# A change to a kernel

A Trainium2 kernel in Tile. Each change is traced through the code before it is run; then its result is given, and at the end why.

## The inputs

From the reference program:

~~~python
D_MODEL = 1024
BATCH = 1
SEQ = 512
DEPTH = 2
RG_WIDTH = D_MODEL // 2
RG_BLOCKS = 8
RG_BLOCK = RG_WIDTH // RG_BLOCKS
CONV_WIDTH = 4
RG_C = 8.0
GLA_HEADS = 4
GLA_VDIM = D_MODEL // 2
GLA_KDIM = GLA_VDIM // 2
GLA_HK = GLA_KDIM // GLA_HEADS
GLA_HV = GLA_VDIM // GLA_HEADS
GLA_LOWRANK = 16
GLA_GATE_TAU = 16.0
GLA_CHUNK = 64
EVEN_IN = 2 * RG_WIDTH + 2 * GLA_KDIM + 2 * GLA_VDIM + GLA_LOWRANK
MIX_WIDTH = RG_WIDTH + GLA_VDIM
FOX_HEADS = 16
FOX_HD = D_MODEL // FOX_HEADS
FOX_BLOCK = 128
ODD_IN = 4 * D_MODEL + FOX_HEADS
D_FF = 4 * D_MODEL
N_EVEN = (DEPTH + 1) // 2
N_ODD = DEPTH // 2
ALPHA = (2 * DEPTH) ** 0.25
BETA = (8 * DEPTH) ** -0.25
LN_EPS = 1e-5
RMS_EPS = 1e-6
kernel_name = "hybrid_rglru_gla_fox_deepnorm_adaln"
~~~

The reference program's inputs, by name, type and shape:

~~~text
x: float32 [1, 512, 1024]
c: float32 [1, 1024]
ada_w: float32 [2, 2, 1024, 3072]
ada_b: float32 [2, 2, 3072]
ln_g: float32 [2, 2, 1024]
ln_b: float32 [2, 2, 1024]
ev_w_in: float32 [1, 1024, 2576]
ev_conv_w: float32 [1, 4, 512]
ev_conv_b: float32 [1, 512]
ev_rg_wa: float32 [1, 8, 64, 64]
ev_rg_ba: float32 [1, 512]
ev_rg_wx: float32 [1, 8, 64, 64]
ev_rg_bx: float32 [1, 512]
ev_rg_lam: float32 [1, 512]
ev_gla_w_up: float32 [1, 16, 256]
ev_gla_b_up: float32 [1, 256]
ev_gla_norm_g: float32 [1, 512]
ev_w_out: float32 [1, 1024, 1024]
od_w_in: float32 [1, 1024, 4112]
od_b_f: float32 [1, 16]
od_q_norm_g: float32 [1, 64]
od_k_norm_g: float32 [1, 64]
od_w_out: float32 [1, 1024, 1024]
mlp_w1: float32 [2, 1024, 4096]
mlp_b1: float32 [2, 4096]
mlp_w2: float32 [2, 4096, 1024]
mlp_b2: float32 [2, 1024]
~~~

## The kernel

This version passes the check below. Parts that the changes do not touch are left out, as marked.

~~~python
import math
from contextlib import ExitStack
import concourse.bass as bass
import concourse.tile as tile
from concourse import mybir
from concourse.masks import make_identity
F32 = mybir.dt.float32
F32R = mybir.dt.float32r
BF16 = mybir.dt.bfloat16
I32 = mybir.dt.int32
AF = mybir.ActivationFunctionType
ALU = mybir.AluOpType
AX = mybir.AxisListType
PSUM = bass.MemoryType.PSUM
DRAM = bass.MemoryType.DRAM
P = 128
D = 1024
S = 512
NT = S // P
KC = D // P
DFF = 4096
ALPHA = (2 * 2) ** 0.25
LN_EPS = 1e-5
RMS_EPS = 1e-6
RSQRT_MAGIC = float(0x5F3759DF)
GK = 0.7978845608028654
GC = 0.044715
NEG = -3.0e38
W_BUFS = 4
WS_BUFS = 2
S2_BUFS = 42
PRED = mybir.dt.uint32
class InOrder:
    def __init__(self, tc, engine, dma=False):
        self._tc, self._engine, self._last, self._dma, self.on = tc, engine, None, dma, False
    def __getattr__(self, name):
        f = getattr(self._engine, name)
        def call(*a, **k):
            x = f(*a, **k)
            if (name == "dma_start") == self._dma:
                if self.on and self._last is not None:
                    self._tc.add_manual_dep(x.ins, self._last.ins.name, mybir.DependencyInfo(
                        mybir.DependencyClass.NoSync, mybir.DependencyReason.DATA), reason="program order")
                self._last = x
            return x
        return call
class Engines:
    def __init__(self, tc):
        nc = tc.nc
        self.sync = InOrder(tc, nc.sync, True)
        self.tensor, self.vector, self.scalar, self.gpsimd = [
            InOrder(tc, e) for e in (nc.tensor, nc.vector, nc.scalar, nc.gpsimd)]
    def order(self, which):
        for c, e in zip("tvsgy", (self.tensor, self.vector, self.scalar, self.gpsimd, self.sync)):
            e.on = c in which
class Trunk:
    def __init__(self, ctx, tc, ins, out):
# ... lines 58 to 60 left out
        pool = lambda name, bufs, **k: ctx.enter_context(tc.tile_pool(name=name, bufs=bufs, **k))
# ... lines 62 to 71 left out
    def ps(self, name="ps"):
        return self.psum.tile([P, 512], F32, tag="ps", name=name)
    def s2(self, name, dtype=F32):
        return self.sp.tile([P, S], dtype, tag="s2", name=name)
    def u8(self, name, dtype=F32R, shape=(4, S)):
        return self.up.tile([P, *shape], dtype, tag="u8", name=name)
    def setup(self):
        nc, i, c = self.nc, self.i, self.const
        self.ident = c.tile([P, P], F32, name="ident")
        make_identity(self.tc.nc, self.ident)
        self.ones = c.tile([P, P], F32, name="ones")
        nc.vector.memset(self.ones, 1.0)
        self.ones_r = c.tile([P, P], F32R, name="ones_r")
        nc.vector.tensor_copy(self.ones_r, self.ones)
        crow = c.tile([KC, P], F32, name="crow")
# ... lines 87 to 91 left out
        craw = c.tile([P, KC], F32, name="craw")
        nc.vector.tensor_copy(craw, pc[:, :KC])
        th = c.tile([P, KC], F32, name="cth")
        nc.scalar.activation(th, craw, AF.Tanh, scale=0.5)
        nc.vector.tensor_scalar(th, th, 0.5, 0.5, op0=ALU.mult, op1=ALU.add)
        self.cs = c.tile([P, KC], F32, name="cs")
        nc.vector.tensor_tensor(self.cs, th, craw, op=ALU.mult)
        self.shift, self.scale1 = {}, {}
        for n in range(4):
            self.shift[n] = c.tile([P, KC], F32, name=f"shift{n}")
            self.scale1[n] = c.tile([P, KC], F32, name=f"scale{n}")
        self.mod_d = {n: self.dram.tile([1, 2 * D], F32, name=f"modd{n}") for n in range(1, 4)}
        self.gate_d = {n: self.dram.tile([1, D], F32, name=f"gated{n}") for n in range(4)}
    def ada_bias(self):
        nc, i, c = self.nc, self.i, self.const
        raw = self.braw
        pt = self.ps()
        nc.tensor.transpose(pt[:, :96], raw[:96], self.ident[:96, :96])
        self.colB = c.tile([P, 96], F32, name="colB")
        nc.vector.tensor_copy(self.colB, pt[:, :96])
    def param_loads(self):
        nc, i = self.nc, self.i
        v = lambda a, s: a.rearrange(s, p=P)
        self.rawR, self.rawA = self.s2("rawR")[:, :P], self.s2("rawA")[:, :P]
        nc.gpsimd.memset(self.rawR, 0.0)
        r, L = 0, []
        load = lambda dst, src: L.append(lambda: nc.sync.dma_start(dst, src))
        for k, src in (
            (16, v(i["ev_conv_w"], "e j (c p) -> (e j c) p")),
# ... lines 121 to 137 left out
    def params(self):
        nc, c = self.nc, self.const
        pt = self.ps()
        nc.tensor.transpose(pt[:, :P], self.rawR, self.ident)
        nc.tensor.transpose(pt[:, P:2 * P], self.rawA, self.ident)
        self.colR = c.tile([P, 41], F32, name="colR")
        nc.vector.tensor_copy(self.colR, pt[:, :41])
        self.colA = c.tile([P, P], F32, name="colA")
        nc.vector.tensor_copy(self.colA, pt[:, P:2 * P])
        self.qg8 = c.tile([P, 1], F32, name="qg8")
        nc.vector.tensor_scalar(self.qg8, self.colR[:, 38:39], 0.125, None, op0=ALU.mult)
        self.hng = c.tile([P, 4], F32, name="hng")
        nc.vector.tensor_scalar(self.hng, self.colR[:, 34:38], 0.5, None, op0=ALU.mult)
        self.hba = c.tile([P, 4], F32, name="hba")
        nc.vector.tensor_scalar(self.hba, self.colR[:, 24:28], 0.5, None, op0=ALU.mult)
    def rg_decay(self):
        nc, c = self.nc, self.const
        lam = self.colR[:, 28:32]
        ab, e, s, s2, acc = [c.tile([P, 4], F32, name=f"lam{k}") for k in range(5)]
# ... lines 157 to 170 left out
        self.c8 = c.tile([P, 8], F32, name="c8")
# ... lines 172 to 176 left out
        tiles = {}
        def load(p):
            if p < len(pieces):
                n, cb, r2 = pieces[p]
                w = self.i["ada_w"][n // 2, n % 2]
                tiles[p] = []
                for q in range(2):
                    st = self.s2(f"ast{n}_{cb}_{r2}_{q}")
                    r = 2 * r2 + q
                    nc.sync.dma_start(st, w[r * P:r * P + P, cb * 512:cb * 512 + 512])
                    tiles[p].append(st)
        def halves(acc):
            hi, lo = self.s2("acch", F32R), self.s2("accl", F32R)
            nc.scalar.copy(hi, acc)
            nc.vector.tensor_tensor(lo, acc, hi.bitcast(F32), op=ALU.subtract)
            return hi, lo
# ... lines 193 to 238 left out
    def tick(self, k=1):
        for _ in range(k):
            for a in self.ada:
                next(a, None)
    def step(self, k=1):
        for _ in range(k):
            if self.later:
                self.later.pop(0)()
    def bc(self, src, name):
        t = []
        for h in range(2):
            x = self.s2(f"{name}_{h}")
            self.nc.sync.dma_start(x, src[:, h * 512:h * 512 + 512].broadcast_to([P, 512]))
            t.append(x)
        return t
    def plan_weights(self):
        i = self.i
        L = []
# ... lines 257 to 259 left out
        def out(w, n):
            for h in range(2):
                for b in range(2):
                    L.append(("half", w, h, b, n))
        def mlp(l):
            w1, w2 = i["mlp_w1"][l], i["mlp_w2"][l]
            up = lambda b: [("ch", w1, b * 512, 256), ("ch", w1, b * 512 + 256, 256)]
            dn = lambda b: [("rows", w2, b * 512, 2 * l + 1), ("rows", w2, b * 512 + 256, 2 * l + 1)]
            L.extend(up(0))
            for b in range(1, 8):
                L.extend(up(b) + dn(b - 1))
            L.extend(dn(7))
        self.wsmall = set()
        def alternate(n0):
            for q in range(n0, len(L)):
                if (q - n0) // 2 % 2:
                    self.wsmall.add(q)
# ... lines 277 to 280 left out
        win = i["od_w_in"][0]
        tok = lambda m, j: ("tok", win, m * D + j * 256)
        L += [tok(0, 0), tok(1, 0), tok(2, 0)]
        for j in range(1, 4):
# ... lines 285 to 292 left out
    def w_dma(self):
# ... lines 294 to 303 left out
        st = self.wp.tile([P, *shape], F32, tag="ws", bufs=WS_BUFS, name="ws")
# ... lines 305 to 307 left out
    def split(self, src, cols, small, eng=None):
# ... lines 309 to 312 left out
        for q in range(n):
# ... lines 314 to 319 left out
            else:
                hi, lo = [self.wp.tile([P, *shape], F32R, tag=x, name=x) for x in ("wh", "wl")]
# ... lines 322 to 326 left out
    def w_pre(self, eng=None):
        nc = self.nc
        if self.n_split >= len(self.wlist):
            return
        while self.n_dma < min(self.n_split + WS_BUFS, len(self.wlist)):
            self.w_dma()
        d = self.wlist[self.n_split]
        st = self.wstage.pop(self.n_split)
        kind = d[0]
        small = self.n_split in self.wsmall
        if kind == "ch":
            r = [self.split(st[:, :, m * P:m * P + P], P, small, eng) for m in range(d[3] // P)]
        elif kind == "tok":
            r = [x for h in range(2) for x in self.split(st[:, 4 * h:4 * h + 4, :], 256, small, eng)]
        elif kind == "half":
            g = self.gates[d[4]][d[2]]
            r = []
            for a in range(2):
                for k in range(2 * a, 2 * a + 2):
                    e = nc.vector if d[4] == 2 and k >= 0 else nc.gpsimd
                    e.tensor_tensor(st[:, k, :], st[:, k, :], g, op=ALU.mult)
                r += self.split(st[:, 2 * a:2 * a + 2, :], 512, small, eng)
        else:
            g = self.gates[d[3]]
            r = []
            for k in range(2):
                for h in range(2):
                    s = st[:, k, h * 512:h * 512 + 512]
                    nc.gpsimd.tensor_tensor(s, s, g[h], op=ALU.mult)
                r.append(self.split(st[:, k:k + 1], 512, small, eng))
        self.wready[self.n_split] = r
        self.n_split += 1
    def w_take(self):
        while self.n_split <= self.n_take:
            self.w_pre()
        r = self.wready.pop(self.n_take)
        self.n_take += 1
        return r
    def mm3(self, ps, terms, first=True, last=True):
        nc = self.nc
        n = len(terms)
        for k, (lh, ll, rh, rl) in enumerate(terms):
            nc.tensor.matmul(ps, lh, rh, start=(first and k == 0), stop=False)
            nc.tensor.matmul(ps, lh, rl, start=False, stop=False)
            nc.tensor.matmul(ps, ll, rh, start=False, stop=(last and k == n - 1))
    def uk(self, k, t0=0, t1=S):
        return (self.uh[k // 4][:, k % 4, t0:t1], self.ul[k // 4][:, k % 4, t0:t1])
    def proj_ch(self, ps, w, t0=0, t1=S):
        self.mm3(ps, [w[k] + self.uk(k, t0, t1) for k in range(KC)])
    def proj_late(self, ps, w, t0, t1):
        nc = self.nc
        for k in range(KC):
            u = self.uk(k, t0, t1)[0]
            nc.tensor.matmul(ps, w[k][0], u, start=(k == 0), stop=False)
            nc.tensor.matmul(ps, w[k][1], u, start=False, stop=False)
        for k in range(KC):
            nc.tensor.matmul(ps, w[k][0], self.uk(k, t0, t1)[1], start=False, stop=(k == KC - 1))
    def proj_tok(self, ps, w, t):
        self.mm3(ps, [self.uk(k, t * P, t * P + P) + w[k] for k in range(KC)])
    def new_u(self):
        self.uh = [self.u8(f"uh{k}") for k in range(2)]
        self.ul = [self.u8(f"ul{k}") for k in range(2)]
    def rsqrt(self, v, n):
        nc = self.nc
        sh = self.tiny.tile([P, n], I32, tag=f"rs_s{n}", name="rs_s")
        nc.vector.tensor_scalar(sh, v.bitcast(I32), 1, None, op0=ALU.logical_shift_right)
        yi = self.tiny.tile([P, n], I32, tag=f"rs_i{n}", name="rs_i")
        nc.vector.tensor_scalar(yi, sh, -1.0, RSQRT_MAGIC - 2.0 ** 31, op0=ALU.mult, op1=ALU.add)
        hv = self.tiny.tile([P, n], F32, tag=f"rs_h{n}", name="rs_h")
        nc.vector.tensor_scalar(hv, v, 0.5, None, op0=ALU.mult)
        y = self.tiny.tile([P, n], F32, tag=f"rs_y{n}", name="rs_y")
        t = self.tiny.tile([P, n], F32, tag=f"rs_t{n}", name="rs_t")
        cur = yi.bitcast(F32)
        for _ in range(3):
# ... lines 401 to 408 left out
    def stats(self, z):
        nc = self.nc
        st = self.tiny.tile([P, 2, 6], F32, tag="st", name="st")
        for h in range(2):
            nc.vector.bn_stats(st[:, h], z[h])
        mv = self.tiny.tile([P, 2], F32, tag="mv", name="mv")
        nc.vector.bn_aggr(mv, st)
        ve = self.tiny.tile([P, 1], F32, tag="ve", name="ve")
        nc.vector.tensor_scalar(ve, mv[:, 1:2], LN_EPS, None, op0=ALU.add)
        return mv[:, 0:1], self.rsqrt(ve, 1)
    def normalize(self, z):
        nc = self.nc
        mu, r = self.stats(z)
        nc.vector.tensor_scalar(z[0], z[0], mu, r, op0=ALU.subtract, op1=ALU.mult)
        nc.vector.tensor_scalar(z[1], z[1], mu, r, op0=ALU.subtract, op1=ALU.mult)
# ... lines 424 to 427 left out
            pt = self.ps("pt")
# ... lines 429 to 442 left out
    def mod_load(self, n):
        self.mod_rows = self.s2(f"modr{n}")[:16, :P]
        self.nc.sync.dma_start(self.mod_rows, self.mod_d[n].rearrange("o (r p) -> (o r) p", p=P))
    def fold(self, n):
        nc = self.nc
        pt = self.ps("pmod")
# ... lines 449 to 452 left out
        G = self.tiny.tile([P, KC], F32, tag="G", bufs=2, name="G")
        B = self.tiny.tile([P, KC], F32, tag="B", bufs=2, name="B")
# ... lines 455 to 460 left out
    def residual_rows(self, n, b2=None, gate=None):
        nc, i = self.nc, self.i
        l, s = (n - 1) // 2, (n - 1) % 2
        A = self.bc(i["ln_g"][l, s:s + 1, :], f"rA{n}")
        B = self.bc(i["ln_b"][l, s:s + 1, :], f"rB{n}")
# ... lines 466 to 468 left out
        if b2 is not None:
            T = self.bc(b2, f"rT{n}")
# ... lines 471 to 474 left out
    def residuals(self, n, X, b2=None, gate=None):
        nc = self.nc
        rows = []
        def some(t, h):
            if not rows:
                rows.extend(self.residual_rows(n, b2, gate))
            nc.gpsimd.tensor_tensor(X[t][h], X[t][h], rows[0][h], op=ALU.mult)
            nc.gpsimd.tensor_tensor(X[t][h], X[t][h], rows[1][h], op=ALU.add)
        self.later += [lambda t=t, h=h: some(t, h) for t in range(NT) for h in range(2)]
    def load_x(self, src):
        X = [[self.s2(f"X{t}_{h}") for h in range(2)] for t in range(NT)]
        for h in range(2):
            for t in range(NT):
                self.nc.sync.dma_start(X[t][h], src[t * P:t * P + P, h * 512:h * 512 + 512])
        return X
    def start(self):
# ... lines 491 to 498 left out
        def load(kc):
# ... lines 500 to 505 left out
            if kc % 2 == 0:
                wst = self.wp.tile([P, 2, 640], F32, tag="ws", bufs=WS_BUFS, name="ws")
# ... lines 508 to 524 left out
        def modulate(kc):
            xs = st[kc][1]
            pt = self.ps("pt")
# ... lines 528 to 531 left out
            for z in range(2):
                nc.tensor.matmul(pc[:, 2 * z:2 * z + 2], ma[:, 0, z], self.ones[:, 0:2], start=True, stop=True)
            nc.vector.tensor_tensor(self.shift[0][:, kc:kc + 1], pc[:, 0:1], self.colB[:, kc:kc + 1], op=ALU.add)
            nc.vector.tensor_scalar(self.scale1[0][:, kc:kc + 1], pc[:, 2:3], self.colB[:, 8 + kc:9 + kc], 1.0,
# ... lines 536 to 544 left out
        def split(kc):
            wst = st[kc][2]
            hi = self.wp.tile([P, 640], F32R, tag="wh", name="wh")
            nc.scalar.copy(hi, wst[:, kc % 2])
            lo = self.wp.tile([P, 640], F32R, tag="wl", name="wl")
            nc.gpsimd.tensor_tensor(lo, wst[:, kc % 2], hi.bitcast(F32), op=ALU.subtract)
            hl[kc] = (hi, lo)
# ... lines 552 to 569 left out
        wz = self.const.tile([P, KC, 16], F32, name="wz")
# ... lines 571 to 577 left out
        wzs = self.const.tile([P, KC, 32], F32R, name="wzs")
        nc.vector.tensor_copy(wzs[:, :, 0:16], wz)
        nc.vector.tensor_tensor(wzs[:, :, 16:32], wz, wzs[:, :, 0:16].bitcast(F32), op=ALU.subtract)
        for kc in range(KC):
            if kc + 3 < KC:
                load(kc + 3)
            if kc == 0:
                loads = self.param_loads()
            for f in loads[3 * kc:3 * kc + 3]:
                f()
            if kc == KC - 2:
                self.w_dma()
            gemm(kc, 0)
            if kc + 1 < KC:
                modulate(kc + 1)
            if kc + 2 < KC:
                sums(kc + 2)
            gemm(kc, 1)
        nc.order("tsv")
        self.w_pre()
        nc.order("")
        self.params()
        self.rg_decay()
        return acc_ps, pz
    def even(self):
        nc, tc, i, s2 = self.nc, self.tc, self.i, self.s2
        acc_ps, pz = self.start()
        self.ada = [self.ada_steps([(0, 4)] + [(1, b) for b in (0, 1, 4)], "g", False),
                    self.ada_steps([(0, 5)] + [(1, b) for b in (2, 3, 5)], "v", False)]
        wup = s2("wup")[:32, 0:256]
        for h in range(2):
            nc.sync.dma_start(wup[16 * h:16 * h + 16, :], i["ev_gla_w_up"][0])
        EA, EB, VV, SS = [self.u8(x, F32) for x in ("EA", "EB", "VV", "SS")]
        WG = [EB[:, 2 + m].rearrange("p (q f) -> p q f", q=4) for m in range(2)]
        for m, nm in enumerate(("ev_rg_wa", "ev_rg_wx")):
            src = i[nm][0].rearrange("(q two) a b -> two a q b", two=2)
            nc.gpsimd.memset(WG[m], 0.0)
            for h in range(2):
                nc.sync.dma_start(WG[m][h * 64:h * 64 + 64, :, h * 64:h * 64 + 64], src[h])
        rmask = s2("rmask")
        nc.gpsimd.memset(rmask, 1.0)
        nc.gpsimd.memset(rmask.rearrange("p (n t) -> p n t", t=64)[:, :, 0:1], 0.0)
        cm = self.const.tile([P, P], PRED, name="cm")
        cf = s2("cf")[:, 0:P]
        nc.gpsimd.memset(cf, 1.0)
        nc.gpsimd.affine_select(out=cf, in_=cf, pattern=[[1, P]], compare_op=ALU.is_ge,
                                fill=0.0, base=0, channel_multiplier=-1)
        nc.gpsimd.memset(cf[0:64, 64:128], 0.0)
        cmb = cm.rearrange("p (o t) -> p o t", o=1).broadcast_to([P, 2, P])
        zs = s2("zs")
        nc.scalar.copy(zs[:32], pz[:32])
        E1, E2, E3, dec = [], [], [], []
        def decays():
            py = self.ps("py"), self.ps("py")
            y, ay = [s2("y"), s2("y")], [s2("ay"), s2("ay")]
            for m in range(2):
                nc.tensor.matmul(py[m], wup[:, m * P:m * P + P], zs[:32], start=True, stop=True)
            nc.order("s")
            for m in range(2):
                nc.scalar.activation(y[m], py[m], AF.Identity, bias=self.colR[:, 32 + m:33 + m])
                nc.scalar.activation(ay[m], py[m], AF.Abs, bias=self.colR[:, 32 + m:33 + m])
            for m in range(2):
                nc.scalar.activation(ay[m], ay[m], AF.Exp, scale=-1.0)
            for m in range(2):
                nc.scalar.activation(ay[m], ay[m], AF.Ln, bias=1.0)
            nc.order("")
            for m in range(2):
                sf = s2("s")
                s = sf.rearrange("p (n t) -> p n t", t=64)
                nc.vector.scalar_tensor_tensor(y[m], y[m], 0.0, ay[m], op0=ALU.min, op1=ALU.subtract)
                nc.vector.tensor_tensor_scan(sf, rmask, y[m], 0.0, op0=ALU.mult, op1=ALU.add)
                e1, e2, e3f = EA[:, m], EA[:, 2 + m], EB[:, m]
                e3 = e3f.rearrange("p (n t) -> p n t", t=64)
                nc.gpsimd.tensor_tensor(e3, s[:, :, 63:64].broadcast_to([P, 8, 64]), s, op=ALU.subtract)
                nc.scalar.activation(e1, sf, AF.Exp, scale=1.0 / 16.0)
                nc.scalar.activation(e2, sf, AF.Exp, scale=-1.0 / 16.0)
                dd = self.const.tile([P, 8], F32, name=f"dec{m}")
                nc.scalar.activation(dd, s[:, :, 63], AF.Exp, scale=1.0 / 16.0)
                nc.scalar.activation(e3f, e3f, AF.Exp, scale=1.0 / 16.0)
                E1.append(e1)
                E2.append(e2)
                E3.append(e3f)
                dec.append(dd)
        XC, RA, RB, RX = [], [], [], []
        def conv(ch):
            xc, pt = s2("xc"), acc_ps[ch]
            cw = lambda j: self.colR[:, 4 * j + ch:4 * j + ch + 1]
            nc.scalar.activation(xc, pt, AF.Identity, scale=cw(3), bias=self.colR[:, 16 + ch:17 + ch])
            for j in range(3):
                d = 3 - j
                nc.vector.scalar_tensor_tensor(xc[:, d:], pt[:, 0:S - d], cw(j), xc[:, d:],
                                               op0=ALU.mult, op1=ALU.add)
            XC.append(xc)
        def rg_gates(ch):
            xc = XC[ch]
            pa, px = self.ps("pa"), self.ps("px")
            nc.tensor.matmul(pa, WG[0][:, ch, :], xc, start=True, stop=True)
            nc.tensor.matmul(px, WG[1][:, ch, :], xc, start=True, stop=True)
            r, ti, T, a2 = s2("rr"), s2("ti"), s2("T"), s2("a2")
            RA.append(s2("RA"))
            RB.append(s2("RB"))
            RX.append(xc)
            ab = s2("ab")
            nc.scalar.activation(ab, pa, AF.Abs, bias=self.colR[:, 20 + ch:21 + ch])
            nc.vector.tensor_scalar(r, pa, self.colR[:, 20 + ch:21 + ch], 0.0, op0=ALU.add, op1=ALU.min)
            nc.scalar.activation(ab, ab, AF.Tanh, scale=0.5)
            nc.scalar.activation(r, r, AF.Exp)
            nc.scalar.activation(ti, px, AF.Tanh, scale=0.5, bias=self.hba[:, ch:ch + 1])
            nc.vector.scalar_tensor_tensor(r, ab, 1.0, r, op0=ALU.add, op1=ALU.mult)
            nc.vector.scalar_tensor_tensor(RX[ch], ti, 1.0, xc, op0=ALU.add, op1=ALU.mult)
            nc.scalar.activation(RA[ch], r, AF.Exp, scale=self.c8[:, ch:ch + 1])
            nc.scalar.activation(T, r, AF.Tanh, scale=self.c8[:, 4 + ch:5 + ch])
            nc.gpsimd.tensor_tensor(a2, RA[ch], RA[ch], op=ALU.mult)
            nc.vector.scalar_tensor_tensor(RB[ch], a2, 1.0, T, op0=ALU.add, op1=ALU.mult)
        gel = []
        def gelu(pt):
            y2, g = s2("y2"), s2("gel")
            nc.scalar.activation(y2, pt, AF.Square)
            nc.gpsimd.tensor_scalar(y2, y2, GC, 1.0, op0=ALU.mult, op1=ALU.add)
            nc.vector.tensor_tensor(y2, y2, pt, op=ALU.mult)
            nc.scalar.activation(y2, y2, AF.Tanh, scale=GK)
            nc.vector.scalar_tensor_tensor(g, y2, 1.0, pt, op0=ALU.add, op1=ALU.mult)
            gel.append(g)
        qd, kd, ke = [], [], []
        w = self.w_take()
        pq = [self.ps("pq") for _ in range(2)]
        self.proj_ch(pq[0], w[0])
        decays()
        conv(0)
        nc.vector.tensor_copy(cm, cf)
        self.w_pre()
        self.proj_ch(pq[1], w[1])
        conv(1)
        self.tick()
        for m in range(2):
            qd.append(s2(f"qd{m}"))
            nc.vector.scalar_tensor_tensor(qd[m], pq[m], 0.125, E1[m], op0=ALU.mult, op1=ALU.mult)
        w = self.w_take()
        for m in range(2):
            pt = self.ps("pk")
            self.proj_ch(pt, w[m])
            if m == 0:
                self.w_pre()
            conv(2 + m)
            kd.append(s2(f"kd{m}"))
            ke.append(s2(f"ke{m}"))
            nc.vector.tensor_tensor(kd[m], pt, E2[m], op=ALU.mult)
            nc.vector.tensor_tensor(ke[m], pt, E3[m], op=ALU.mult)
            self.tick()
        gelu(acc_ps[4])
        V = [VV[:, t] for t in range(NT)]
        KE, kts = [], []
        def ke_t(t):
            pt = self.ps("pke")
            for m in range(2):
                nc.tensor.transpose(pt[:, m * P:m * P + P], ke[m][:, t * P:t * P + P], self.ident)
            if t % 2 == 0:
                kts.append(s2(f"ket{t}"))
            kt = kts[-1][:, (t % 2) * 256:(t % 2) * 256 + 256]
            nc.scalar.copy(kt, pt[:, 0:256])
            KE.append(kt)
        AT, on = {}, {}
        AT2 = [s2(f"at{t}") for t in range(NT)]
        for t in range(NT):
            nc.gpsimd.memset(AT2[t], 0.0)
        def scores(t):
            at2 = AT2[t]
            for par in range(2):
                d0 = par * 64
                pa = self.ps("pat")
                for m in range(2):
                    nc.tensor.matmul(pa[:, m * P:m * P + P], kd[m][d0:d0 + 64, t * P:t * P + P],
                                     qd[m][d0:d0 + 64, t * P:t * P + P], start=True, stop=True)
                at = at2[:, par * 256:par * 256 + 256].rearrange("p (m t) -> p m t", m=2)
                nc.vector.copy_predicated(at, cmb, pa[:, 0:256].rearrange("p (m t) -> p m t", m=2))
                AT[t, par] = at
        for w2 in range(2):
            w = self.w_take()
            for t in range(NT):
                pt = self.ps("pv")
                self.proj_tok(pt[:, 0:256], w, t)
                if t == 0:
                    self.w_pre()
                nc.scalar.copy(V[t][:, w2 * 256:w2 * 256 + 256], pt[:, 0:256])
                if t == 1:
                    rg_gates(w2)
                self.tick()
                if w2 == 0:
                    ke_t(t)
                else:
                    scores(t)
        sg = []
        def silu(w):
            pt = self.ps("pg")
            self.proj_ch(pt, w)
            tg, g = s2("tg"), s2("sg")
            nc.scalar.activation(tg, pt, AF.Tanh, scale=0.5)
            nc.vector.scalar_tensor_tensor(g, tg, 1.0, pt, op0=ALU.add, op1=ALU.mult)
            sg.append(g)
        ST = [SS[:, n // 2, (n % 2) * 256:(n % 2) * 256 + 256].rearrange("p (m v) -> p m v", m=2) for n in range(8)]
        nc.gpsimd.memset(ST[0], 0.0)
        def state(n):
            t, r0 = n // 2, (n % 2) * 64
            pt = self.ps("pkv")
            for h in range(4):
                m, d0 = h // 2, (h % 2) * 64
                nc.tensor.matmul(pt[d0:d0 + 64, m * P:m * P + P], KE[t][r0:r0 + 64, h * 64:h * 64 + 64],
                                 V[t][r0:r0 + 64, h * P:h * P + P], start=True, stop=True)
            for m in range(2):
                nc.vector.scalar_tensor_tensor(ST[n + 1][:, m], ST[n][:, m], dec[m][:, n:n + 1],
                                               pt[:, m * P:m * P + P], op0=ALU.mult, op1=ALU.add)
        def outs(t):
            on[t] = s2("ot")
            pos = []
            for par in range(2):
                d0, at = par * 64, AT.pop((t, par))
                po = self.ps("po")
                for m in range(2):
                    h = 2 * m + par
                    nc.tensor.matmul(po[:, m * P:m * P + P], at[:, m, :], V[t][:, h * P:h * P + P],
                                     start=True, stop=False)
                    for hf in range(2):
                        n = 2 * t + hf
                        nc.tensor.matmul(po[hf * 64:hf * 64 + 64, m * P:m * P + P],
                                         qd[m][d0:d0 + 64, n * 64:n * 64 + 64], ST[n][d0:d0 + 64, m, :],
                                         start=False, stop=True)
                pos.append(po)
            sq = s2("sq")
            for par in range(2):
                half = slice(par * 256, par * 256 + 256)
                nc.scalar.copy(on[t][:, half], pos[par][:, 0:256])
                nc.scalar.activation(sq[:, half], pos[par][:, 0:256], AF.Square)
            nc.vector.tensor_reduce(ss[:, 4 * (t % 2):4 * (t % 2) + 4], sq.rearrange("p (h v) -> p h v", h=4),
                                    op=ALU.add, axis=AX.X)
        def norms(t0):
            nc.vector.tensor_scalar(ss, ss, 1.0 / 128.0, RMS_EPS, op0=ALU.mult, op1=ALU.add)
            r = self.rsqrt(ss, 8)
            for q in range(2):
                x = on[t0 + q].rearrange("p (h v) -> p h v", h=4)
                rb = r[:, 4 * q:4 * q + 4].rearrange("p (h o) -> p h o", o=1).broadcast_to([P, 4, P])
                nc.vector.tensor_tensor(x, x, rb, op=ALU.mult)
        mixh = [self.u8(f"mh{k}") for k in range(2)]
        mixl = [self.u8(f"ml{k}") for k in range(2)]
        def put(k, f):
            nc.scalar.copy(mixh[k // 4][:, k % 4], f)
            nc.vector.tensor_tensor(mixl[k // 4][:, k % 4], f, mixh[k // 4][:, k % 4].bitcast(F32), op=ALU.subtract)
        def rg_put(ch):
            f = s2("rgo")
            nc.vector.scalar_tensor_tensor(f, RB[ch], 0.5, gel[ch], op0=ALU.mult, op1=ALU.mult)
            put(ch, f)
        w = self.w_take()
        silu(w[0])
        rg_gates(2)
        self.tick()
        for n in range(4):
            state(n)
        self.w_pre()
        silu(w[1])
        rg_gates(3)
        self.tick()
        for n in range(4, 7):
            state(n)
        w = self.w_take()
        silu(w[0])
        self.w_pre()
        nc.order("s")
        for ch in range(4):
            nc.scalar.activation(RB[ch], RB[ch], AF.Sqrt, scale=0.25)
        nc.order("")
        for ch in range(4):
            nc.gpsimd.tensor_tensor(RX[ch], RX[ch], RB[ch], op=ALU.mult)
        ss = self.tiny.tile([P, 8], F32, tag="ss8", name="ss")
        outs(0)
        outs(1)
        norms(0)
        self.tick()
        silu(w[1])
        for ch in range(4):
            nc.vector.tensor_tensor_scan(RB[ch], RA[ch], RX[ch], 0.0, op0=ALU.mult, op1=ALU.add)
        self.w_pre()
        self.tick()
        wy = self.w_take() + self.w_take()
        def yr(ch):
            pt = self.ps("pyr")
            self.proj_ch(pt, wy[ch - 1])
            gelu(pt)
            rg_put(ch)
        rg_put(0)
        ss = self.tiny.tile([P, 8], F32, tag="ss8", name="ss")
        outs(2)
        outs(3)
        norms(2)
        yr(1)
        self.tick()
        self.gates[0] = self.bc(self.gate_d[0], "gate0")
        self.w_pre()
        yr(2)
        self.tick()
        for h in range(4):
            pt = self.ps("pot")
            for t in range(NT):
                b = ((h % 2) * 2 + h // 2) * P
                nc.tensor.transpose(pt[:, t * P:t * P + P], on[t][:, b:b + P], self.ident)
            f = s2("glo")
            nc.vector.scalar_tensor_tensor(f, pt, self.hng[:, h:h + 1], sg[h], op0=ALU.mult, op1=ALU.mult)
            put(4 + h, f)
        self.w_pre()
        yr(3)
        self.tick()
        return mixh, mixl
    def mix_out(self, l, X, mixh, mixl, order):
        nc, tc, i = self.nc, self.tc, self.i
        n = 2 * l
        for h in range(2):
            ws = self.w_take() + self.w_take()
            for t in range(NT):
                tok = slice(t * P, t * P + P)
                pt = self.ps("pw")
                terms = [(mixh[k // 4][:, k % 4, tok], mixl[k // 4][:, k % 4, tok]) + ws[k] for k in order]
                self.mm3(pt, terms[:2], True, False)
                if h == 1 and t >= 2:
                    self.to_u(X[t - 2], t - 2, G, Bc)
                self.mm3(pt, terms[2:], False, True)
                self.tick(2)
                if h == 0 and t == 1:
                    self.tick(99)
                    self.gates[n + 1] = self.bc(self.gate_d[n + 1], f"gate{n + 1}")
                    self.mod_load(n + 1)
                if l == 0:
                    nc.vector.scalar_tensor_tensor(X[t][h], X[t][h], ALPHA, pt, op0=ALU.mult, op1=ALU.add)
                else:
                    nc.vector.tensor_tensor(X[t][h], X[t][h], pt, op=ALU.add)
                if h == 1:
                    if t == 0:
                        G, Bc = self.fold(n + 1)
                        self.new_u()
                    self.normalize(X[t])
                if t % 2 == 0:
                    self.w_pre(nc.gpsimd if h else None)
        def rest(t):
            self.to_u(X[t], t, G, Bc)
            if t == 3:
                self.residuals(n + 1, X, i["mlp_b2"][l:l + 1, :], self.gates[n + 1])
        return X, rest
    def mlp(self, l, X, rest, last):
        nc, i = self.nc, self.i
        n = 2 * l + 1
        nb = 8
        def up(b):
            hh, hl = self.u8("hh"), self.u8("hl")
            ws = self.w_take() + self.w_take()
            pts = [self.ps("p1") for _ in range(4)]
            if b == 0:
                part = lambda f, t0, t1: self.proj_late(pts[f][:, t0 * P:t1 * P], ws[f], t0 * P, t1 * P)
                part(0, 0, 2)
                rest(2)
                part(1, 0, 2)
                part(2, 0, 2)
                rest(3)
                part(3, 0, 2)
            for f in range(4):
                if b == 0:
                    part(f, 2, 4)
                else:
                    self.proj_ch(pts[f], ws[f])
                if f % 2 == 0:
                    self.w_pre()
                col = 64 + l * 32 + b * 4 + f
                r, h2 = self.s2("r"), self.s2("h2")
                nc.scalar.activation(r, pts[f], AF.Relu, bias=self.colA[:, col:col + 1])
                nc.scalar.activation(hh[:, f], r, AF.Square)
                nc.vector.tensor_tensor(h2, r, r, op=ALU.mult)
                nc.vector.tensor_tensor(hl[:, f], h2, hh[:, f].bitcast(F32), op=ALU.subtract)
                if b:
                    self.step(2)
                    if f % 2:
                        self.tick()
            return hh, hl
        def down(b, hh, hl, mid=None, after=None, byhalf=False):
            ws = self.w_take() + self.w_take()
            for t in range(NT):
                tok = slice(t * P, t * P + P)
                pts = [self.ps("p2") for _ in range(2)]
                def product(k, h, c=slice(0, 512)):
                    self.mm3(out(h, c), [(hh[:, k, tok], hl[:, k, tok]) + tuple(w[:, c] for w in ws[k][h])],
                             k == 0, k == 3)
                end = last and byhalf and t == NT - 1
                if end:
                    pts.append(self.ps("p2"))
                out = lambda h, c: pts[2 if c.start else h][:, c]
                halves = (slice(0, 256), slice(256, 512))
                if end:
                    order = [(k, 0) for k in range(4)] + [(k, 1, c) for c in halves for k in range(4)]
                elif byhalf:
                    order = [(k, h) for h in range(2) for k in range(4)]
                else:
                    order = [(k, h) for k in range(4) for h in range(2)]
                for q, kh in enumerate(order):
                    if q == 2 and mid is not None:
                        mid(t)
                    product(*kh)
                    if byhalf and q == 3:
                        nc.vector.tensor_tensor(X[t][0], X[t][0], pts[0], op=ALU.add)
                if t % 2 == 0:
                    self.w_pre()
                for h in range(1 if byhalf else 0, 2):
                    for c in halves if end else (slice(0, 512),):
                        nc.vector.tensor_tensor(X[t][h][:, c], X[t][h][:, c], out(h, c), op=ALU.add)
                if after is not None:
                    after(t)
                if t % 2:
                    self.tick()
        prev = up(0)
        for b in range(1, nb):
            cur = up(b)
            down(b - 1, *prev)
            prev = cur
        self.tick(99)
        if last:
            g = self.bc(i["ln_g"][1, 1:2, :], "fg")
            bb = self.bc(i["ln_b"][1, 1:2, :], "fb")
            eps = self.const.tile([P, 1], F32, name="eps")
            nc.gpsimd.memset(eps, LN_EPS)
            def after(t):
                end = t == NT - 1
                cols = [(h, c) for h in range(2) for c in (0, 256)] if end else [(0, None), (1, None)]
                part = lambda x, h, c: x[h] if c is None else x[h][:, c:c + 256]
                st = self.tiny.tile([P, len(cols), 6], F32, tag=f"st{len(cols)}", name="st")
                for q, (h, c) in enumerate(cols):
                    nc.vector.bn_stats(st[:, q], part(X[t], h, c))
                mv = self.tiny.tile([P, 2], F32, tag="mv", name="mv")
                nc.vector.bn_aggr(mv, st)
                mu = mv[:, 0:1]
                sd = self.tiny.tile([P, 3], F32, tag="sd", name="sd")
                r = sd[:, 1:2]
                nc.scalar.activation(sd[:, 0:1], mv[:, 1:2], AF.Sqrt, bias=eps)
                onv = (0, 1) if end else (1,) if t == NT - 2 else ()
                for h in onv:
                    nc.vector.scalar_tensor_tensor(X[t][h], X[t][h], mu, g[h], op0=ALU.subtract, op1=ALU.mult)
                nc.vector.reciprocal(r, sd[:, 0:1])
                if not end:
                    nc.vector.tensor_scalar(sd[:, 2:3], mu, r, -1.0, op0=ALU.mult, op1=ALU.mult)
                for h, c in [(0, None)] + cols[2:] if end else cols:
                    x = part(X[t], h, c)
                    if h in onv:
                        nc.vector.scalar_tensor_tensor(x, x, r, part(bb, h, c), op0=ALU.mult, op1=ALU.add)
                    else:
                        nc.scalar.activation(x, x, AF.Identity, scale=r, bias=sd[:, 2:3])
                        nc.gpsimd.tensor_tensor(x, x, g[h], op=ALU.mult)
                        nc.gpsimd.tensor_tensor(x, x, bb[h], op=ALU.add)
                    c0 = h * 512 + (c or 0)
                    nc.sync.dma_start(self.out[0, t * P:t * P + P, c0:c0 + x.shape[1]], x)
            down(nb - 1, *prev, after=after, byhalf=True)
            return
        self.mod_load(n + 1)
        G, Bc = self.fold(n + 1)
        def mid(t):
            if t >= 2:
                self.to_u(X[t - 2], t - 2, G, Bc)
        def after(t):
            if t == 0:
                self.new_u()
            self.normalize(X[t])
            for h in range(2):
                nc.sync.dma_start(self.xd[t * P:t * P + P, h * 512:h * 512 + 512], X[t][h])
        down(nb - 1, *prev, mid=mid, after=after, byhalf=True)
        return lambda t: self.to_u(X[t], t, G, Bc)
    def fox(self, rest):
        nc, tc, i, s2 = self.nc, self.tc, self.i, self.s2
        win = i["od_w_in"][0]
        OG, QK, ST, VS, DM, PR, PT, GT = [], {}, {}, {}, {}, {}, {}, {}
        og = lambda kc: OG[kc // 4][:, kc % 4]
        heads = lambda ap: ap.rearrange("p (a d) -> p a d", d=64)
        def v_units(j):
            w = self.w_take()
            VS[j] = self.u8(f"vs{j}")
            split = VS[j].rearrange("p t (a two d) -> p t a two d", a=4, two=2)
            def unit(t):
                pt = self.ps("pfv")
                self.proj_tok(pt[:, 0:256], w, t)
                if t == 0:
                    self.w_pre()
                hi, lo = split[:, t, :, 0, :], split[:, t, :, 1, :]
                nc.scalar.copy(hi, heads(pt[:, 0:256]))
                nc.vector.tensor_tensor(lo, heads(pt[:, 0:256]), hi.bitcast(F32), op=ALU.subtract)
            return unit
        def qk_units(j, m):
            w = self.w_take()
            pts = {}
            QK[j, m] = [s2("qt") for _ in range(2)]
            ssq = self.tiny.tile([P, 16], F32, tag="ssq", name="ssq")
            def unit(t):
                b = t // 2
                if t % 2 == 0:
                    pts[b] = self.ps("pqk")
                pt, qt = pts[b], QK[j, m][b]
                self.proj_tok(pt[:, (t % 2) * 256:(t % 2) * 256 + 256], w, t)
                if t == 0:
# ... lines 1076 to 1091 left out
        def stack(j, pr, m):
            pt = self.ps("pqt")
            for t in range(NT):
                c0 = (t % 2) * 256 + pr * P
                nc.tensor.transpose(pt[:, t * P:t * P + P], QK[j, m][t // 2][:, c0:c0 + P], self.ident)
            h0 = 4 * j + 2 * pr
            if m == 1:
                kl = s2("kl", F32R)
            for hd in range(2):
# ... lines 1101 to 1108 left out
                else:
                    nc.scalar.activation(x[b:b + 64], src, AF.Copy, scale=g)
                    nc.vector.scalar_tensor_tensor(kl[a:a + 64], src, g, x[a:a + 64].bitcast(F32),
                                                   op0=ALU.mult, op1=ALU.subtract)
                ST[h0 + hd, m] = x
            if m == 1:
                ST[h0, 2] = ST[h0 + 1, 2] = kl
        def forget_weights():
            wf = s2("wf")[:, 0:P].rearrange("p (k f) -> p k f", k=KC)
            nc.sync.dma_start(wf, win[:, 4 * D:4 * D + 16].rearrange("(k p) f -> p k f", p=P))
            ws = s2("wfs", F32R)[:, 0:384].rearrange("p (k f) -> p k f", k=KC)
            nc.gpsimd.memset(ws.bitcast(F32), 0.0)
            nc.vector.tensor_copy(ws[:, :, 0:16], wf)
            nc.vector.tensor_tensor(ws[:, :, 32:48], wf, ws[:, :, 0:16].bitcast(F32), op=ALU.subtract)
            return ws
        def forget():
# ... lines 1125 to 1139 left out
            self.fd = self.dram.tile([16, S], F32, name="fd")
            nc.sync.dma_start(self.fd, F)
            self.Fc = self.const.tile([P, NT, 16], F32, name="Fc")
            def cols():
                pt = self.ps("pft")
                for t in range(NT):
                    nc.tensor.transpose(pt[:, t * 16:t * 16 + 16], F[:, t * P:t * P + P], self.ident[:16, :16])
                nc.vector.tensor_copy(self.Fc.rearrange("p t h -> p (t h)"), pt[:, 0:64])
            return cols
        SEG = [(0, 0), (1, 0), (0, 128), (2, 0)]
        def seg(tiles, t, c0=0, c1=None):
            k, o = SEG[t]
            return tiles[k][:, o + c0:o + (c1 if c1 is not None else (t + 1) * P)]
        def att_decay(h):
            nf = s2("nf")
            nc.sync.dma_start(nf, self.fd[h:h + 1, :].broadcast_to([P, S]))
            dm = [s2("Dm") for _ in range(3)]
            for t in (1, 0, 2, 3):
                nc.gpsimd.tensor_scalar(seg(dm, t), nf[:, 0:(t + 1) * P], -1.0, self.Fc[:, t, h:h + 1],
                                        op0=ALU.mult, op1=ALU.add)
                dg = seg(dm, t, t * P)
                nc.gpsimd.affine_select(out=dg, in_=dg, pattern=[[-1, P]], compare_op=ALU.is_ge,
                                        fill=NEG, base=0, channel_multiplier=1)
            DM[h] = dm
        def att_scores(h):
            q, kh, kl = ST.pop((h, 0)), ST.pop((h, 1)), ST.pop((h, 2))
            a = (h % 2) * 64
            dm = DM.pop(h)
            mx = self.tiny.tile([P, 3, 4], F32, tag="mx", name="mx")
            sm, pts = [s2("Sm") for _ in range(3)], [self.ps("psc") for _ in range(3)]
            for t in (1, 0, 2, 3):
                n, c = (t + 1) * P, slice(t * P, t * P + P)
                nc.tensor.matmul(seg(pts, t), q[:, c], kh[:, 0:n], start=True, stop=False)
                nc.tensor.matmul(seg(pts, t), q[a:a + 64, c], kl[a:a + 64, 0:n], start=False, stop=True)
            for t in (1, 0, 2, 3):
                nc.vector.tensor_tensor_reduce(seg(sm, t), seg(pts, t), seg(dm, t), 1.0, NEG,
                                               ALU.add, ALU.max, mx[:, 0, t:t + 1])
            nc.vector.tensor_scalar(mx[:, 1], mx[:, 0], -1.0, None, op0=ALU.mult)
# ... lines 1178 to 1181 left out
        def att_norm(h):
            sm, mx = PR[h]
            rc = self.tiny.tile([P, 4], F32, tag="rc", name="rc")
            nc.vector.reciprocal(rc, mx[:, 2])
            for t in (0, 1, 2, 3):
                nc.gpsimd.tensor_scalar(seg(sm, t), seg(sm, t), rc[:, t:t + 1], 1.0, op0=ALU.mult, op1=ALU.mult)
# ... lines 1188 to 1254 left out
        def stream():
            for j in range(1, 4):
                for make in (lambda: qk_units(j, 0), lambda: qk_units(j, 1), lambda: v_units(j)):
                    u = make()
                    for t in range(NT):
                        yield lambda: u(t)
            for j in range(4):
                u = g_units(j)
                for m in range(2):
                    for half in range(2):
                        yield lambda: u(m, half)
        units = stream()
        def run(k=1):
            for _ in range(k):
                f = next(units, None)
                if f:
                    f()
        mix = {}
        def gated(kc):
            x = og(kc)
            nc.vector.scalar_tensor_tensor(x, GT.pop(kc), 1.0, x, op0=ALU.add, op1=ALU.mult)
# ... lines 1276 to 1286 left out
        steps = {
            "a": lambda h: att_scores(h + 1) if h < 15 else None,
            "d": lambda h: att_decay(h + 2) if h < 14 else None,
            "n": lambda h: att_norm(h + 1) if h < 15 else None,
            "t": att_transpose,
            "v": att_values,
            "u": lambda h: run(),
            "0": lambda h: stack(h // 4 + 1, 0, 0) if h < 12 else None,
            "1": lambda h: stack(h // 4 + 1, 0, 1) if h < 12 else None,
            "2": lambda h: stack(h // 4 + 1, 1, 0) if h < 12 else None,
            "3": lambda h: stack(h // 4, 1, 1),
        }
        orders = ("aduntu3uv", "datunuuv", "adnu0ut1uv", "audntu2uv")
        for h in range(16):
# ... lines 1301 to 1303 left out
            if j == 3:
                if e == 0:
                    self.gates[2] = self.bc(self.gate_d[2], "gate2")
                if e == 1:
                    X = self.load_x(self.xd)
# ... lines 1309 to 1324 left out
    def run(self):
        self.xd = self.dram.tile([S, D], F32, name="xd")
        mix = self.even()
        X, rest = self.mix_out(0, self.load_x(self.i["x"][0]), *mix, (0, 1, 2, 4, 5, 6, 7, 3))
        self.ada = [self.ada_steps([(n, b) for n in (2, 3) for b in range(0, 6, 2)], "g", True),
                    self.ada_steps([(n, b) for n in (2, 3) for b in range(1, 6, 2)], "v", True)]
        rest = self.mlp(0, X, rest, False)
        X, *mix = self.fox(rest)
        X, rest = self.mix_out(1, X, *mix, range(KC))
        self.mlp(1, X, rest, True)
_INS = ["x", "c", "ada_w", "ada_b", "ln_g", "ln_b", "ev_w_in", "ev_conv_w", "ev_conv_b", "ev_rg_wa", "ev_rg_ba",
        "ev_rg_wx", "ev_rg_bx", "ev_rg_lam", "ev_gla_w_up", "ev_gla_b_up", "ev_gla_norm_g", "ev_w_out", "od_w_in",
        "od_b_f", "od_q_norm_g", "od_k_norm_g", "od_w_out", "mlp_w1", "mlp_b1", "mlp_w2", "mlp_b2"]
_OUTS = [((1, 512, 1024), "float32")]
def kernel(**inputs):
# ... lines 1340 to 1344 left out
    for name in _INS:
        a = _np.ascontiguousarray(inputs[name])
        arrays[f"in_{name}_dram"] = a
        args[name] = nc.dram_tensor(f"in_{name}_dram", a.shape, mybir.dt.from_np(a.dtype), kind="ExternalInput").ap()
    outs = []
    for k, (shape, dtype) in enumerate(_OUTS):
        outs.append(nc.dram_tensor(f"out_{k}_dram", shape, mybir.dt.from_np(_np.dtype(dtype)),
                                   kind="ExternalOutput").ap())
    with tile.TileContext(nc, schedule_with_timeline_sim=True) as tc:
        with ExitStack() as ctx:
            Trunk(ctx, tc, args, outs[0]).run()
# ... lines 1356 to 1358 left out
~~~

## The check

Each version is built for the chip and then run in the instruction-level simulator with its race detector on. The run must end, and the outputs must be finite and agree with the reference within bounds. A version can fail by a data race, a semaphore race, a deadlock, NaN or inf, wrong values, a read of memory that it has not written, or a refusal by the build. The simulator fills memory that was never written with NaN and refuses most reads of bytes that still belong to an earlier tile. Tile gives a tile its slot at its first write; tiles of one tag take their slots in the order in which the code first writes them, while other ready work may be reordered; a deadlock over slots is found when the kernel is built. The race detector takes semaphore waits and drains, with what follows from them, as order. Queue order serves between TensorE's matmuls and transposes, except in the row-tile case below; on another engine it does not order a compute instruction's write after an earlier compute instruction's read, whatever the distance. It also counts as data races, when nothing orders them, two engines on one PSUM bank and 32-partition quadrant, reads included; two matmuls from different row tiles of one tiling mode into one bank and quadrant; and two Pool instructions in which different Q7 cores both read or both write the same 16 partitions, the cores being counted from each operand's start partition. A wait on an engine's compute instruction covers its earlier compute instructions. Most reads of SBUF or PSUM bytes last written under another tensor's name are refused, padding included.

## Change 1, to the kernel above

~~~diff
--- before.py
+++ after.py
@@ -776,16 +776,20 @@
             sg.append(g)
         ST = [SS[:, n // 2, (n % 2) * 256:(n % 2) * 256 + 256].rearrange("p (m v) -> p m v", m=2) for n in range(8)]
         nc.gpsimd.memset(ST[0], 0.0)
-        def state(n):
-            t, r0 = n // 2, (n % 2) * 64
+        def states(t):
             pt = self.ps("pkv")
-            for h in range(4):
-                m, d0 = h // 2, (h % 2) * 64
-                nc.tensor.matmul(pt[d0:d0 + 64, m * P:m * P + P], KE[t][r0:r0 + 64, h * 64:h * 64 + 64],
-                                 V[t][r0:r0 + 64, h * P:h * P + P], start=True, stop=True)
-            for m in range(2):
-                nc.vector.scalar_tensor_tensor(ST[n + 1][:, m], ST[n][:, m], dec[m][:, n:n + 1],
-                                               pt[:, m * P:m * P + P], op0=ALU.mult, op1=ALU.add)
+            chunks = [n for n in (2 * t, 2 * t + 1) if n < 7]
+            for n in chunks:
+                r0, c0 = (n % 2) * 64, (n % 2) * 256
+                for h in range(4):
+                    m, d0 = h // 2, (h % 2) * 64
+                    nc.tensor.matmul(pt[d0:d0 + 64, c0 + m * P:c0 + m * P + P], KE[t][r0:r0 + 64, h * 64:h * 64 + 64],
+                                     V[t][r0:r0 + 64, h * P:h * P + P], start=True, stop=True)
+            for n in chunks:
+                for m in range(2):
+                    c0 = (n % 2) * 256 + m * P
+                    nc.vector.scalar_tensor_tensor(ST[n + 1][:, m], ST[n][:, m], dec[m][:, n:n + 1],
+                                                   pt[:, c0:c0 + P], op0=ALU.mult, op1=ALU.add)
         def outs(t):
             on[t] = s2("ot")
             pos = []
@@ -829,14 +833,14 @@
         silu(w[0])
         rg_gates(2)
         self.tick()
-        for n in range(4):
-            state(n)
+        states(0)
+        states(1)
         self.w_pre()
         silu(w[1])
         rg_gates(3)
         self.tick()
-        for n in range(4, 7):
-            state(n)
+        states(2)
+        states(3)
         w = self.w_take()
         silu(w[0])
         self.w_pre()
~~~

### Trace

1. The hunks in order.
 - Hunk 1: `state(n)` becomes `states(t)`. One `pt = self.ps("pkv")` (tag "ps", [128, 512] fp32 = 2048 bytes per partition) now serves chunks 2t and 2t+1. Chunk parity picks `r0` (operand partitions 0 or 64) and `c0` (output columns 0 or 256). The Vector updates of `ST[n + 1]` move behind all the matmuls and read `pt[:, c0:c0 + P]`.
 - Hunk 2: the calls `state(0..3)` become `states(0)`, `states(1)`; `state(4..6)` become `states(2)`, `states(3)`. "ps" tiles taken here fall from seven to four. No new pool tag, SBUF tile or hand-written semaphore.

2. Loop bounds. t=0: chunks [0, 1]. t=1: [2, 3]. t=2: [4, 5]. t=3: `if n < 7` leaves [6] out of (6, 7). The highest write is `ST[7]`; `ST` holds eight entries, 0 to 7. The highest decay column is `dec[m][:, 6:7]` of an [P, 8] tile. The set of chunks equals the old 0..6. Closed.

3. Output columns. For n even, c0=0: m=0 writes columns 0:128 and m=1 writes 128:256. For n odd, c0=256: 256:384 and 384:512. The last byte is 512*4 = 2048, exactly one bank. The Vector loop recomputes `c0 = (n % 2) * 256 + m * P`: n=0 reads 0:128 and 128:256, n=1 reads 256:384 and 384:512. These match the matmuls. For t=3, columns 256:512 are neither written nor read. Each read column is written on all 128 partitions, since h even gives d0=0 and h odd gives d0=64. No unwritten read.

4. Accumulation flags. Each matmul has `start=True, stop=True`. Could a later start destroy an earlier chunk's product? The Trainium skill's PSUM page says a first matmul clears written bits over the bank and quadrants, not the data, and then overwrites only its own output. Nothing accumulates onto these columns afterwards, so every value survives. In values, the hunk computes what the old code did.

5. The recurrence. `ST[n + 1][:, m]` from `ST[n][:, m]`: with chunks [0, 1], the order on Vector is ST[1] m=0, m=1, then ST[2] m=0, m=1. ST[2] reads ST[1], a same-engine read after write, which Tile's dependency tracking sees through the SS tile and synchronises. `ST[0]` is set by `nc.gpsimd.memset(ST[0], 0.0)`. Operands are one PSUM tensor, one SBUF tensor and one pointer scalar, the same forms as before. Legal.

6. Sources. `KE[t]` comes from `ke_t(t)` in the w2 == 0 trips, t=0..3. `V[t]` is filled over both w2 trips. Both loops end before `states(0)`. No moved read precedes its write.

7. Position of the matmuls in the PE array. For n=0, h=0: lhsT `KE[0][0:64, 0:64]`, rhs `V[0][0:64, 0:128]`, K=64, M=64, output `pt[0:64, 0:128]`. This is row tile 0, column tile 0 of the 64x64 mode. h=1: row tile 0, output partitions 64:128, columns 0:128. h=2: row tile 0, partitions 0:64, columns 128:256. h=3: row tile 0, partitions 64:128, columns 128:256. All four share one row tile, so within chunk 0 their order is the TensorE queue's.
 For n=1, h=0: lhsT `KE[0][64:128, 0:64]`, rhs `V[0][64:128, 0:128]`, output `pt[0:64, 256:384]`. That is row tile 64, column tile 0, into the same `pt`, so the same bank and quadrants 0 and 1.
 h=1 goes to `pt[64:128, 256:384]`, quadrants 2 and 3, again from row tile 64.

8. Question: are chunk 0's and chunk 1's matmuls ordered? The columns are disjoint, but the bank and the quadrants are the same. The Trainium skill's PSUM page says different row tiles cannot access one PSUM bank at the same time, that the ISA does not restrict it, and that two TensorE writes from different row tiles of one tiling mode into one bank and quadrant raise a collision error or give silently wrong sums. The check counts exactly that pair, and queue order does not serve across row tiles. So disjoint columns do not help.

9. Could a wait fall between them? Between chunk 0's h=3 and chunk 1's h=0 the code has no other engine's work that follows chunk 0: the Vector updates stand in a second `for n in chunks` loop after every matmul. Chunk 1's operands, `KE[0]` and `V[0]`, are tiles that chunk 0 also reads, completed by ScalarE copies earlier, so any wait on those copies says nothing about chunk 0's matmuls. The slot of `pt` is taken at chunk 0's first matmul; chunk 1 waits on no release. Tile leaves two TensorE instructions to queue order, which is the very case that does not cover row tiles. A TensorE wait on something that itself depends on chunk 0's matmuls, or an explicit drain, would be needed, and the only readers of `pt` come later. Other PE work interleaved by the scheduler would not supply one by design. The race stands for t=0.

10. The old code. `state(n)` took a fresh `pt` for each n, and `r0` was constant inside it. Chunk 0 and chunk 1 wrote different live banks, and reuse of a bank passes through the Vector reads. That separation is what the hunk removes.

11. Do other shared banks in the printed code do the same, which would show the pattern to be tolerated? `scores(t)` takes a new `pa` for each `par`, so d0 is constant per bank. `outs(t)` takes a new `po` per `par`: a K=128 product, then K=64 products all at the same d0 with only the output half varying. `att_scores` in its printed lines mixes K=128 with one 64-row position `a`. No printed bank receives 64-row matmuls from both 0 and 64.

12. Remaining trips. t=1 (chunks 2, 3) and t=2 (chunks 4, 5) repeat the same pair with other slots. t=3 has one chunk, r0=0, and is clean. The Vector reads of `pt` wait for the last matmuls through Tile's same-bank tracking, so TensorE against Vector on this bank is ordered. Fewer "ps" tiles, each still released by its Vector reads, add no cycle over slots: the readers of `pt` depend only on ST, dec and `pt`.

13. Weighing. Shapes, columns, flags, recurrence and slots close. The pair that stays open is `pt[d0:d0 + 64, c0 + m * P:...]` written from `r0 = 0` and from `r0 = 64` in one call, same bank and quadrant, with no semaphore between. It is present in every call with two chunks and does not depend on the schedule. The first fault expected is a data race reported in `states(0)` between the matmuls of chunk 0 and chunk 1.

Verdict before the run: it fails with a data race (chance of passing: 4 in 100).

### Result

The version failed with a data race.

~~~text
PsumBankConflict: PSUM bank conflict (core 0): PE WRITE(pkv_1426) and the earlier PE WRITE(pkv_1426) both use PSUM bank 0, partitions 0-31, and nothing orders them: the earlier instruction is PE instruction #539 and engine PE is only synchronized with PE instructions through #504. PSUM collision: two Tensor Engine matmuls from different row tiles (stationary operands at SBUF partitions 0 and 64, tiling mode 64x64) write the same PSUM bank quadrant (partitions 0-63 and 0-63) without ordering. The PE array runs different row tiles of one tiling mode concurrently; on trn2 this is NRT error 1004 (PSUM_COLLISION) at 4 or more fp32 columns per matmul and silently wrong sums at 1-2 columns.
Prior Instruction I-1429 :  PE Matmult out=[dt.float32@pkv_1426_set+128:[[512, 64], [1, 128]]] in=[dt.float32@VV_639_set+256:[[2048, 64], [1, 128]], dt.float32@ket0_949_set+128:[[512, 64], [1, 64]]] start_tensor_calc=True stop_tensor_calc=True tile_size=(64, 64) tile_position=(0, 0) 
Current Instruction I-1431 :  PE Matmult out=[dt.float32@pkv_1426_set+256:[[512, 64], [1, 128]]] in=[dt.float32@VV_639_set+131072:[[2048, 64], [1, 128]], dt.float32@ket0_949_set+32768:[[512, 64], [1, 64]]] start_tensor_calc=True stop_tensor_calc=True tile_size=(64, 64) tile_position=(64, 0) 
~~~

## Trying a fix

Steps 7 to 9 found it. I-1429 is chunk 0, h=2, at `tile_position=(0, 0)`; I-1431 is chunk 1, h=0, at `(64, 0)`. Both write `pkv_1426`, bank 0, partitions 0-63. A repair must give each bank one row tile, so chunks of equal parity should share.

~~~diff
--- before.py
+++ after.py
@@ -777,9 +777,9 @@
         ST = [SS[:, n // 2, (n % 2) * 256:(n % 2) * 256 + 256].rearrange("p (m v) -> p m v", m=2) for n in range(8)]
         nc.gpsimd.memset(ST[0], 0.0)
-        def states(t):
-            pt = self.ps("pkv")
-            chunks = [n for n in (2 * t, 2 * t + 1) if n < 7]
+        def states(chunks):
+            pts = [self.ps("pkv") for _ in range(2)]
             for n in chunks:
-                r0, c0 = (n % 2) * 64, (n % 2) * 256
+                t, pt = n // 2, pts[n % 2]
+                r0, c0 = (n % 2) * 64, (t % 2) * 256
                 for h in range(4):
                     m, d0 = h // 2, (h % 2) * 64
@@ -788,7 +788,7 @@
             for n in chunks:
                 for m in range(2):
-                    c0 = (n % 2) * 256 + m * P
+                    c0 = (n // 2 % 2) * 256 + m * P
                     nc.vector.scalar_tensor_tensor(ST[n + 1][:, m], ST[n][:, m], dec[m][:, n:n + 1],
-                                                   pt[:, c0:c0 + P], op0=ALU.mult, op1=ALU.add)
+                                                   pts[n % 2][:, c0:c0 + P], op0=ALU.mult, op1=ALU.add)
         def outs(t):
             on[t] = s2("ot")
@@ -834,12 +834,10 @@
         rg_gates(2)
         self.tick()
-        states(0)
-        states(1)
+        states(range(4))
         self.w_pre()
         silu(w[1])
         rg_gates(3)
         self.tick()
-        states(2)
-        states(3)
+        states(range(4, 7))
         w = self.w_take()
         silu(w[0])
~~~

The banks hold chunks 0/2, 1/3, 4/6 and 5, each pair at one `r0` and in columns 0:256 and 256:512, so queue order suffices within each bank. Four "ps" tiles remain, as the change intended. Two are now live together, as in `outs`; their readers need only `ST`, `dec` and these banks, so no slot cycle is expected. All matmuls still precede the Vector reads. The remaining risk is an unforeseen scheduling or slot effect, and it is small. Chance of passing: 93 in 100.

The patched version passed the check.

The run confirms that one row tile per bank removes the race and that the outputs stay within bounds; the patched version was not run on a chip. The patch cures the fault and keeps four "ps" tiles. One row tile per bank is not the only repair, as the try's word "must" suggests: a wait between the two row tiles would serve too. It gives up pairing neighbouring chunks: two `pkv` tiles are live at once, and in the code the first Vector update now stands after the matmuls of four chunks, or three in the second call. No other printed place needs mending.

## Why change 1 failed

Queue order does not cover two row tiles of one tiling mode that write one PSUM bank and quadrant, even in disjoint columns. The check's text and the Trainium skill's PSUM page give this rule. In the original kernel `pt = self.ps("pkv")` inside `state(n)` gave each chunk its own tile. A chip would be harmed: each matmul writes 128 columns, and the message gives error 1004 from 4 columns (not run).

The trace in hindsight. Step 8 decided it, with step 9 showing that no wait falls between the chunks. The message confirms the 64x64 tiling mode and the row tiles of step 7. The failing run stops in the first `pkv` tile, so it leaves the values of steps 3 to 5 and the repeats of step 12 untested in that version. The patched version uses other columns and another grouping, so its pass confirms its own values and slots and not those of the failing version.

To carry over. When matmuls of fewer than 128 rows are packed into one PSUM tile, list for each bank and quadrant the operands' start partitions: two row tiles of one tiling mode there need a wait or an explicit drain between them, or separate banks or quadrants, even where the columns are disjoint.
